# A change to a kernel

A Trainium2 kernel in raw Bass. Each change is traced through the code before it is run; then its result is given, and at the end why.

## The inputs

From the reference program:

~~~python
D_MODEL = 1024
BATCH = 1
SEQ = 256
DEPTH = 1
D_INNER = D_MODEL
M_WIDTH = D_INNER // 2
M_HEADS = 4
M_HEAD_DIM = M_WIDTH // M_HEADS
H_WIDTH = D_INNER - M_WIDTH
H_GROUPS = 8
HYENA_ORDER = 2
N_DIR = 2
CHUNK = 128
FILTER_EMB = 33
FILTER_HIDDEN = 64
N_SIN = 3
DECAY_TARGET = 1e-2
FAST_DECAY_PCT = 0.3
SLOW_DECAY_PCT = 1.5
D_FF = 4 * D_MODEL
N_GATE = 2 * N_DIR * M_HEADS
EPS = 1e-6
OFF_MQ = 0
OFF_MK = OFF_MQ + M_WIDTH
OFF_HV = OFF_MK + M_WIDTH
OFF_HX1 = OFF_HV + H_WIDTH
OFF_HX2 = OFF_HX1 + H_WIDTH
N_CONV = OFF_HX2 + H_WIDTH
OFF_MV = N_CONV
OFF_MO = OFF_MV + M_WIDTH
OFF_GATE = OFF_MO + M_WIDTH
N_IN = OFF_GATE + N_GATE
MIX_WIDTH = D_MODEL
ATTN_WIDTH = MIX_WIDTH // 2
POOL_WIDTH = MIX_WIDTH - ATTN_WIDTH
N_HEADS = 8
HEAD_DIM = ATTN_WIDTH // N_HEADS
DILATED_BRANCHES = ((128, 1), (512, 4), (2048, 16))
MAX_SPAN = 2048
Q_BLOCK = 128
POOL_WINDOWS = (2, 4, 8, 16)
POOL_GROUP = POOL_WIDTH // len(POOL_WINDOWS)
PEER_HEADS = 8
PEER_NKEYS = 128
N_MOD = 6
def setup_inputs(seed=0):
    out = dict(first_inputs(seed))
    for name, value in second_inputs(seed + 1).items():
        if name != "x":
            out[name + "_2"] = value
    return out
def setup_inputs(seed=0):
    import zlib
    import numpy as np
    out = dict(_drawn_inputs(seed))
    spreads = {}
    factors = {'b_ada_2': 7.25, 'norm1_g_2': 7.321, 'pool_scale_2': 5.168, 'norm2_g_2': 4.818}
    for name, (base, spread) in spreads.items():
        noise = np.random.default_rng([zlib.crc32(name.encode()), seed]).standard_normal(out[name].shape)
        drawn = base * np.exp(spread * noise) if base else spread * noise
        out[name] = __import__('jax').numpy.asarray(drawn.astype(out[name].dtype))
    for name, factor in factors.items():
        out[name] = (out[name] * factor).astype(out[name].dtype)
    return out
~~~

## The kernel

This version passes the check below. Parts that the changes do not touch are left out, as marked.

~~~python
import math
from contextlib import ExitStack
import numpy as np
import concourse.bass as bass
import concourse.mybir as mybir
P = 128
T = 256
TT = T // P
D = 1024
DC = D // P
FF = 4 * D
HALF = 512
HC = HALF // P
M_HEADS = 4
FILTER_EMB, FILTER_HIDDEN = 33, 64
A_HEADS, A_DIM = 8, 64
HEAD_ORDER = (0, 2, 4, 6, 1, 3, 5, 7)
BRANCHES = ((128, 1), (512, 4), (2048, 16))
WINDOWS = (2, 4, 8, 16)
# ... lines 20 to 25 stand in the diff
LOWEST = -3.0e38
BESIDE = 36
GROUP = 4
RING = 4
TILE = D
F32 = mybir.dt.float32
F32R = mybir.dt.float32r
U32 = mybir.dt.uint32
ALU = mybir.AluOpType
ACT = mybir.ActivationFunctionType
# ... lines 36 to 38 left out
for _name, _n in (("conv", 20), ("ogate", 4), ("value", 4), ("out", 8), ("mlp_in", 32), ("mlp_out", 32),
                  ("qk", 8), ("pool_in", 4), ("value2", 4), ("out2", 8), ("peer_q", 16)):
    STREAM[_name] = _at
    _at += _n
N_TILES = _at
COLS = {}
_at = 0
for _name, _n in (("norm_mix_pre", DC), ("norm_mix_post", DC), ("norm_mlp_pre", DC), ("norm_mlp_post", DC),
                  ("tap0", 20), ("tap1", 20), ("tap2", 20), ("conv_b", 20), ("mlstm_norm", HC),
                  ("hyena_norm", HC), ("norm1", DC), ("pool_scale", HC), ("norm2", DC), ("final", DC),
                  ("b_ada", N_MOD * DC), ("c", DC), ("b_gates", 1), ("filt_b", 3), ("filt_freq", 3)):
    COLS[_name] = _at
    _at += _n
# ... lines 52 to 58 stand in the diff
CONST1 = {}
# ... lines 60 to 66 stand in the diff
COUNT_AT = A_HEADS * P + A_HEADS * T
ATT_COLS = COUNT_AT + HC * T
class Queue:
    def __init__(self, engine, sem):
        self.engine, self.sem, self.n, self.i, self.per = engine, sem, 32, None, 0
        engine.sem_inc(sem, self.n)
    def after(self, *steps):
        for sem, value in steps:
            self.engine.wait_ge(sem, value)
    def mark(self, instruction):
        instruction.then_inc(self.sem, 1)
        self.n += 1
        return (self.sem, self.n if self.i is None else self.n + self.i * self.per)
    def enter(self, i, per):
        self.i, self.per, self.first = i, per, self.n
    def again(self, i):
        self.i, self.n = i, self.first
    def leave(self, trips):
        assert self.n == self.first + self.per, (self.n - self.first, self.per)
        self.n = self.first + trips * self.per
        self.i = None
        return (self.sem, self.n)
    def before(self, nth):
        assert self.first + nth > self.per
# ... lines 91 to 96 stand in the diff
          fbias_d, poolw_d, keys_d, out_d):
    ctx = ExitStack()
    with ctx:
        def sem(name):
            return ctx.enter_context(nc.semaphore(name))
        def sb(name, shape, stack=ctx, dt=F32):
            return stack.enter_context(nc.sbuf_tensor(name, [P, *shape], dt))
        PE = Queue(nc.tensor, sem("pe_steps"))
        VE = Queue(nc.vector, sem("vector_steps"))
        SE = Queue(nc.scalar, sem("scalar_steps"))
        GP = Queue(nc.gpsimd, sem("gpsimd_steps"))
        banks = [ctx.enter_context(nc.psum_tensor(f"bank{n}", [P, 512], F32)) for n in range(8)]
        freed = {}
        def free(*numbers):
            PE.after(*(freed[b] for b in numbers if b in freed))
# ... lines 112 to 117 left out
        rstd = sb("rstd", [T])
        mod = sb("mod", [N_MOD * DC])
        gain = sb("gain", [DC])
        table_out = sb("table_out", [8])
        before_peer = ctx.enter_context(ExitStack())
        sumsq = sb("sumsq", [T], before_peer)
        square = sb("square", [RING, T], before_peer)
        def col(name, c=0, n=1, rows=P):
            return cols[0:rows, COLS[name] + c:COLS[name] + c + n]
        def col_at(name, c):
            return cols[:, bass.ds(c + COLS[name], 1)]
# ... lines 129 to 135 stand in the diff
            engine.dma_start(out, in_).then_inc(s, 16)
            return (s, 16)
        tables = [0]
        def load_table(function):
            n = tables[0]
            tables[0] += 1
            SE.mark(nc.scalar.activation(table_out[:, n:n + 1], eps_col, function))
        tile_loaded = [sem(f"tile_loaded{k}") for k in range(RING)]
        half_used = sem("half_used")
        nc.tensor.sem_inc(half_used, 2 * RING)
# ... lines 146 to 152 left out
        half_rounded, half_split = sem("half_rounded"), sem("half_split")
        whole = [0]
        def split(k, j, beside=None):
# ... lines 156 to 160 left out
            for half in range(2):
                at = slice(half * HALF, (half + 1) * HALF)
                nc.scalar.wait_ge(*used(j - 2, half))
                nc.scalar.copy(w_hi[:, k % 2, at], ring[:, k, at]).then_inc(half_rounded, 1)
# ... lines 165 to 167 left out
                nc.vector.tensor_tensor(w_lo[:, k % 2, at], ring[:, k, at], w_hi[:, k % 2, at],
# ... lines 169 to 175 left out
        def product3(out, k, j, rhs, first=True, last=True, inputs=None):
            for half in range(2):
                PE.after(parts_of(j, half), *(inputs[half:half + 1] if inputs else ()))
                for c in range(half * DC // 2, (half + 1) * DC // 2):
                    at = slice(c * P, (c + 1) * P)
# ... lines 181 to 185 left out
        def product(out, k, j, rhs, first=True, last=True):
# ... lines 187 to 193 left out
        def into_parts(src, at, ready):
            SE.after(*ready)
            s = SE.mark(nc.scalar.copy(h_hi[:, at:at + 2, :], src))
            VE.after(s)
            return VE.mark(nc.vector.tensor_tensor(h_lo[:, at:at + 2, :], src, h_hi[:, at:at + 2, :],
                                                   ALU.subtract))
        def linear(name, n, evict, queues, beside=None, last=False, inputs=None):
# ... lines 201 to 203 left out
            def trip(i, follow=True):
# ... lines 205 to 211 left out
                for k in range(RING):
                    j = base + i * RING + k
                    q, nth = evict.frees[k]
# ... lines 215 to 227 left out
            steps = [q.leave(trips) for q, _ in queues]
# ... lines 229 to 240 left out
        def copied_layer(name, n, dst, squares=False, last=False, inputs=None):
            evict = Evict(dst, squares)
            queues = [(SE, evict.steps * RING)] + ([(GP, RING)] if squares else [])
            return linear(name, n, evict, queues, last=last, inputs=inputs)
        def values(name, v_sb, scale=None):
# ... lines 246 to 249 left out
            for k in range(RING):
                split((k + 1) % RING, base + k + 1)
                for c in (2 * k, 2 * k + 1):
                    PE.after(parts_of(base + k, c % 2))
                    at = slice((c % 2) * HALF, (c % 2 + 1) * HALF)
# ... lines 255 to 264 left out
        def inverse_root(summed, bank, width=D):
            SE.after(summed)
            root = freed[bank] = SE.mark(nc.scalar.activation(rstd[:, :], banks[bank][:, 0:T], ACT.Sqrt,
                                                              bias=eps_col, scale=1.0 / width))
# ... lines 269 to 282 left out
        def chunk_square(src, c, bank, ready, square=square):
# ... lines 284 to 294 left out
        def part_chunk(src, c, gain, ready, shift=None):
            SE.after(ready)
            rounded = SE.mark(nc.scalar.activation(h_hi[:, c, :], src[:, c, :], ACT.Identity,
                                                   scale=1.0 if gain is None else gain,
                                                   bias=0.0 if shift is None else shift))
            VE.after(rounded)
            if shift is None:
                rest = nc.vector.scalar_tensor_tensor(h_lo[:, c, :], src[:, c, :], gain, h_hi[:, c, :], ALU.mult,
                                                      ALU.subtract)
            else:
                rest = nc.vector.scalar_tensor_tensor(h_lo[:, c, :], src[:, c, :], shift, h_hi[:, c, :], ALU.add,
                                                      ALU.subtract)
            return VE.mark(rest)
        def residual_chunk(y, c, gain):
            GP.after(VE.mark(nc.vector.scalar_tensor_tensor(y[:, c, :], y[:, c, :], gain, rstd[:, :], ALU.mult,
                                                            ALU.mult)))
            return GP.mark(nc.gpsimd.tensor_tensor(xT[:, c, :], xT[:, c, :], y[:, c, :], ALU.add))
        def adaptive_parts(tmp, normed, shift):
            VE.after(normed)
            steps = []
            for c in range(DC):
                s = VE.mark(nc.vector.scalar_tensor_tensor(tmp[:, c, :], xT[:, c, :], gain[:, c:c + 1], rstd[:, :],
                                                           ALU.mult, ALU.mult))
                if c:
                    steps.append(part_chunk(tmp, c - 1, None, products, modulation(shift, c - 1)))
                products = s
            steps.append(part_chunk(tmp, DC - 1, None, products, modulation(shift, DC - 1)))
            return [steps[DC // 2 - 1], steps[DC - 1]]
        def modulation(n, c):
            return mod[:, n * DC + c:n * DC + c + 1]
        def adaptive_gain(name, scale):
            return VE.mark(nc.vector.scalar_tensor_tensor(gain[:, :], mod[:, scale * DC:(scale + 1) * DC], 1.0,
                                                          col(name, 0, DC), ALU.add, ALU.mult))
        loaded_x = load(nc.sync, "x", xT[:, :, :], x_d)
        loaded_const = load(nc.scalar, "const", const[:, :], const_d)
        loaded_cols = load(nc.scalar, "cols", cols[:, :], cols_d)
        nc.sync.wait_ge(*loaded_x)
        for q in (SE, PE, VE, GP):
            q.after(loaded_cols, loaded_const, loaded_x)
# ... lines 334 to 340 stand in the diff
            gate_w = sb("gate_w", [DC, 16], one)
            gates = sb("gates", [T], one)
            f1 = sb("f1", [FILTER_HIDDEN], one)
            f23 = sb("f23", [2, FILTER_HIDDEN], one)
            hid = sb("hid", [T], one)
            turns = sb("turns", [T], one)
            kb = sb("kb", [2, TT, HALF], one)
            kf = sb("kf", [2, TT, HALF], one)
            ks = sb("ks", [2, TT, HALF], one)
# ... lines 350 to 355 left out
            def c1v(name, n, rows=P):
                return c1[0:rows, CONST1[name]:CONST1[name] + n]
            window = c1v("window", TT * HALF).rearrange("p (a n) -> p a n", a=TT)
            fwd_cos = c1v("fwd_cos", TT * T).rearrange("p (a n) -> p a n", a=TT)
            fwd_sin = c1v("fwd_sin", TT * T).rearrange("p (a n) -> p a n", a=TT)
            fwd_cos_a = c1v("fwd_cos_a", TT * P).rearrange("p (a n) -> p a n", a=TT)
            fwd_sin_a = c1v("fwd_sin_a", TT * P).rearrange("p (a n) -> p a n", a=TT)
            inv_cos = c1v("inv_cos", TT * T).rearrange("p (a n) -> p a n", a=TT)
            inv_sin = c1v("inv_sin", TT * T).rearrange("p (a n) -> p a n", a=TT)
            dir_mask = c1v("dir_mask", TT * 2 * T).rearrange("p (a d n) -> p a (d n)", a=TT, d=2)
            scratch = sb("scratch", [DC, T], one)
            for n in range(2):
                at = slice(n * RING, (n + 1) * RING)
                s = SE.mark(nc.scalar.activation(scratch[:, at, :], xT[:, at, :], ACT.Square))
            VE.after(s)
            for n in (4, 2):
                VE.after(VE.mark(nc.vector.tensor_tensor(scratch[:, 0:n, :], scratch[:, 0:n, :],
                                                         scratch[:, n:2 * n, :], ALU.add)))
            s = VE.mark(nc.vector.tensor_tensor(sumsq[:, :], scratch[:, 0, :], scratch[:, 1, :], ALU.add))
            steps = [part_chunk(xT, c, col("norm_mix_pre", c), loaded_x) for c in range(DC)]
            h_ready = [steps[DC // 2 - 1], steps[DC - 1]]
            split(0, 0)
            GP.after(h_ready[1])
            whole_ready = GP.mark(nc.gpsimd.tensor_tensor(scratch[:, :, :], h_hi[:, :, :], h_lo[:, :, :], ALU.add))
            normed = inverse_rms(4, s)
            VE.after(normed)
            def filter_layer(n, lhsT, rhs, ready):
                H = FILTER_HIDDEN
                PE.after(*ready)
                free(5)
# ... lines 386 to 388 left out
                s = VE.mark(nc.vector.tensor_scalar(h, banks[5][0:H, 0:T], col("filt_b", n, rows=H),
                                                    col("filt_freq", n, rows=H), ALU.add, ALU.mult))
                freed[5] = s
                magic = 1.5 * 2.0**23
                VE.after(s)
                s = VE.mark(nc.vector.tensor_scalar(w, h, 1.0 / (2 * math.pi), magic, ALU.mult, ALU.add))
                VE.after(s)
                s = VE.mark(nc.vector.tensor_scalar(w, w, -magic, None, ALU.add))
                c_1, c_2 = 6.28125, 0.0019350051879882812
                for part in (c_1, c_2, 2 * math.pi - c_1 - c_2):
                    VE.after(s)
                    s = VE.mark(nc.vector.scalar_tensor_tensor(h, w, -part, h, ALU.mult, ALU.add))
# ... lines 401 to 404 left out
            def input_gates():
                PE.after(whole_ready, loaded_gw)
                free(6)
                for c in range(DC):
                    mm = nc.tensor.matmul(banks[6][0:16, 0:T], gate_w[:, c, :], scratch[:, c, :], start=c == 0,
                                        stop=c == DC - 1)
                VE.after(PE.mark(mm))
                s = freed[6] = VE.mark(nc.vector.tensor_tensor(gates[0:16, :], banks[6][0:16, 0:T], rstd[0:16, :],
                                                               ALU.mult))
                SE.after(s)
# ... lines 415 to 439 stand in the diff
            free(5)
            for t in range(TT):
                mm = nc.tensor.matmul(banks[5][:, t:t + 1], rstd[0:1, t * P:(t + 1) * P], ones[0:1, 0:1],
                                      start=True, stop=True)
            rstd_col = sb("rstd_col", [TT], one)
            VE.after(PE.mark(mm))
            rstd_col_ready = freed[5] = VE.mark(nc.vector.tensor_copy(rstd_col[:, :], banks[5][:, 0:TT]))
            gates_ready = input_gates()
            filt = filter_layer(1, f23[0:FILTER_HIDDEN, 0, :], hid[0:FILTER_HIDDEN, :], [filt])
            base = STREAM["ogate"]
            for k in range(RING):
                fetch(k, base + k, tiles_d[base + k:base + k + 1])
                free(k)
# ... lines 453 to 455 left out
                s = freed[k] = VE.mark(nc.vector.tensor_tensor(og[:, k, :], banks[k][:, 0:T], rstd[:, :], ALU.mult))
                SE.after(s)
                og_ready = SE.mark(nc.scalar.activation(og[:, k, :], og[:, k, :], ACT.Sigmoid))
            qk_ready = SE.mark(nc.scalar.activation(cv[:, 12:20, :], cv[:, 12:20, :], ACT.Silu))
            filt = filter_layer(2, f23[0:FILTER_HIDDEN, 1, :], hid[0:FILTER_HIDDEN, :], [filt])
            PE.after(og_ready)
            SE.after(rstd_col_ready)
            v_ready = values("value", v_sb, rstd_col)
            rows = {n: sb(n, [2, T], one) for n in ("lf", "row_a", "csum", "cgate", "peak", "negm")}
            def row(name):
                return rows[name][0:M_HEADS, :, :]
            PE.after(gates_ready)
            free(4, 5)
            for kind in range(4):
                bank = banks[4 + kind % 2]
                mm = nc.tensor.matmul(bank[0:M_HEADS, (kind // 2) * T:(kind // 2 + 1) * T],
                                      const[0:16, CONST["ident"] + 4 * kind:CONST["ident"] + 4 * kind + 4],
                                      gates[0:16, :], start=True, stop=True)
            gates_rows = PE.mark(mm)
            def bank_row(b):
                return banks[b][0:M_HEADS, :].rearrange("p (d t) -> p d t", d=2)
            SE.after(gates_rows)
            s = SE.mark(nc.scalar.activation(row("row_a"), bank_row(5), ACT.Abs))
            SE.after(s)
            s = SE.mark(nc.scalar.activation(row("row_a"), row("row_a"), ACT.Exp, scale=-1.0))
            SE.after(s)
            s = SE.mark(nc.scalar.activation(row("row_a"), row("row_a"), ACT.Ln, bias=1.0))
            VE.after(s)
            s = VE.mark(nc.vector.scalar_tensor_tensor(row("lf"), bank_row(5), 0.0, row("row_a"), ALU.min,
# ... lines 485 to 491 stand in the diff
                s = VE.mark(nc.vector.tensor_tensor_scan(along("csum", d), scan_ones, along("lf", d), 0.0,
                                                         ALU.mult, ALU.add))
            VE.after(s)
            s = VE.mark(nc.vector.tensor_tensor(row("cgate"), bank_row(4), row("csum"), ALU.subtract))
            VE.after(s)
            cgate_ready = freed[4] = s
            for d in range(2):
                s = VE.mark(nc.vector.tensor_tensor_scan(along("peak", d), along("cgate", d), along("cgate", d),
                                                         0.0, ALU.max, ALU.max))
# ... lines 501 to 506 left out
            free(6)
            for d in range(2):
                for t in range(TT):
                    at = (d * TT + t) * M_HEADS
                    mm = nc.tensor.transpose(banks[6][:, at:at + M_HEADS],
                                             rows["cgate"][0:M_HEADS, d, t * P:(t + 1) * P],
                                             const[0:M_HEADS, CONST["ident"]:CONST["ident"] + M_HEADS])
            mm = PE.mark(mm)
            ccol = sb("ccol", [2 * TT * M_HEADS], one)
            VE.after(mm)
            ccol_ready = freed[6] = VE.mark(nc.vector.tensor_copy(ccol[:, :], banks[6][:, 0:2 * TT * M_HEADS]))
            fbias_s = sem("loaded_fbias")
            PE.after(filt)
            for order in range(2):
                for d, dst in ((0, kf), (1, kb)):
                    for t in range(TT):
                        b = 2 * d + t
                        free(b)
                        w = (d * 2 + order) * HALF
                        mm = PE.mark(nc.tensor.matmul(banks[b][:, :], hid[0:FILTER_HIDDEN, t * P:(t + 1) * P],
                                                      f4[0:FILTER_HIDDEN, w:w + HALF], start=True, stop=True))
                        VE.after(mm)
                        s = freed[b] = VE.mark(nc.vector.tensor_tensor(dst[:, order, t, :], banks[b][:, :],
# ... lines 530 to 548 left out
            for o in range(2):
                for f in range(TT):
                    at = slice(f * P, (f + 1) * P)
# ... lines 552 to 567 left out
            yr = cv[:, 0:HC, :].rearrange("p (a b) n -> p a (b n)", a=TT)
            yi = cv[:, HC:DC, :].rearrange("p (a b) n -> p a (b n)", a=TT)
            prod = sb("prod", [TT, HALF], one)
            def multiply_spectra(z, order, ready):
                PE.after(*ready)
                free(0, 1, 2, 3)
                done = []
                for f in range(TT):
                    at = slice(f * P, (f + 1) * P)
# ... lines 577 to 600 left out
            parts = sb("parts", [2 * T], one)
            hm = mixT[:, 0:HC, :]
            def mlstm_head(h):
# ... lines 604 to 606 left out
                for t in range(TT):
                    mm = nc.tensor.matmul(scores[:, t * T:(t + 1) * T], cv[:, 16 + h, t * P:(t + 1) * P],
                                          cv[:, 12 + h, :], start=True, stop=True)
                sel = c1v("head_rows", M_HEADS * P, M_HEADS)[:, h * P:(h + 1) * P]
                nc.tensor.matmul(peaks[:, :], sel, rows["peak"][0:M_HEADS, :, :], start=True, stop=True)
                mm = PE.mark(nc.tensor.matmul(negms[:, :], sel, rows["negm"][0:M_HEADS, :, :], start=True,
# ... lines 613 to 615 left out
                for t in range(TT):
                    s = freed[5] = VE.mark(nc.vector.tensor_tensor(k_tok[:, t, :], peaks[:, :], dir_mask[:, t, :],
                                                                   ALU.add))
                    SE.after(s)
                    for d in range(2):
                        at = (d * TT + t) * M_HEADS + h
                        e = SE.mark(nc.scalar.activation(k_tok[:, t, d * T:(d + 1) * T],
                                                         k_tok[:, t, d * T:(d + 1) * T], ACT.Exp,
                                                         bias=ccol[:, at:at + 1]))
                    VE.after(e)
                    s = VE.mark(nc.vector.scalar_tensor_tensor(
                        k_tok[:, t, :].rearrange("p (d n) -> p d n", d=2),
                        scores[:, t * T:(t + 1) * T].unsqueeze(1).to_broadcast([P, 2, T]), float(P) ** -0.5,
                        k_tok[:, t, :].rearrange("p (d n) -> p d n", d=2), ALU.mult, ALU.mult))
                g = freed[6] = SE.mark(nc.scalar.activation(guard[:, :], negms[:, :], ACT.Exp))
                PE.after(s)
                for t in range(TT):
                    mm = nc.tensor.matmul(den[:, :], ones, k_tok[:, t, :], start=t == 0, stop=t == TT - 1)
                summed = PE.mark(mm)
                for t in range(TT):
                    mm = nc.tensor.matmul(scores[:, :], v_sb[:, t, h * P:(h + 1) * P], k_tok[:, t, :],
                                          start=t == 0, stop=t == TT - 1)
                nums = PE.mark(mm)
                VE.after(summed, g)
                s = VE.mark(nc.vector.scalar_tensor_tensor(parts[:, :], den[:, :], -1.0, guard[:, :], ALU.mult,
                                                           ALU.max))
                VE.after(s)
                s = VE.mark(nc.vector.tensor_tensor(parts[:, :], den[:, :], parts[:, :], ALU.max))
                VE.after(s)
                freed[7] = s
                s = VE.mark(nc.vector.reciprocal(parts[:, :], parts[:, :]))
# ... lines 647 to 654 stand in the diff
            for t in range(TT):
                at = slice(t * P, (t + 1) * P)
                free(t)
                for n, (mat, y) in enumerate(((inv_cos, yr), (inv_sin, yi))):
                    for f in range(TT):
                        mm = nc.tensor.matmul(banks[t][:, :], mat[:, f, at], y[:, f, :], start=n + f == 0,
                                              stop=n + f == TT)
                mm = PE.mark(mm)
                VE.after(mm)
                z_ready = freed[t] = VE.mark(nc.vector.tensor_tensor(zx[:, 0, t, :], banks[t][:, :], zx[:, 1, t, :],
                                                                     ALU.mult))
# ... lines 666 to 720 stand in the diff
            steps, parts, lag = [], [], 2
            for c in range(DC + lag):
                if c < DC:
                    steps.append(residual_chunk(yT, c, col("norm_mix_post", c)))
                if c >= lag:
                    parts.append(part_chunk(xT, c - lag, col("norm_mlp_pre", c - lag), steps[c - lag]))
                    summed = chunk_square(xT, c - lag, 5, steps[c - lag])
            normed = inverse_root(summed, 5)
            h_ready = [parts[DC // 2 - 1], parts[DC - 1]]
            mix_done = normed
        with ExitStack() as two:
            ff_hi, ff_lo = (sb(n, [FF // P, T], two, F32R) for n in ("ff_hi", "ff_lo"))
            yT = sb("yT2", [DC, T], two)
            scratch = sb("scratch2", [DC, T], two)
            NQ = N_MOD * D // (2 * RING)
# ... lines 736 to 738 left out
            ada_loaded = [sem(f"ada_loaded{b}") for b in range(RING)]
            SE.after(mix_done)
            VE.after(SE.mark(nc.scalar.activation(sc[:, :], col("c", 0, DC), ACT.Silu)))
            load_table(ACT.Sqrt)
            GP.after(mix_done)
            VE.after(GP.mark(nc.gpsimd.memset(acc[:, :], 0.0)))
            begun = SE.last()
            def added(half, b):
                return VE.before(b + 1 if half else 2 * b + 2)
            def ada_load(half, i, b):
# ... lines 749 to 751 left out
                nc.sync.dma_start(ada_w[b][:, :], ada_d[bass.ds(i, 1), :, q * NQ:(q + 1) * NQ]
                                  .rearrange("a p n -> p (a n)")).then_inc(ada_loaded[b], 16)
            def ada_add(half, i, b):
# ... lines 755 to 757 left out
                dst = acc[:, q * NQ:(q + 1) * NQ]
                VE.mark(nc.vector.scalar_tensor_tensor(dst, ada_w[b][:, :], sc[:, bass.ds(i, 1)], dst,
# ... lines 760 to 778 left out
            steps = linear("mlp_in", FF // P, Relu2(), [(SE, RING), (VE, 2 * RING), (GP, 2 * RING)],
# ... lines 780 to 785 left out
            with nc.Fori(0, DC) as i:
# ... lines 787 to 793 left out
                for k in range(RING):
                    j = base + i * RING + k
                    split((k + 1) % RING, j + 1)
                    product3(banks[4][:, 0:T], k, j, lambda c: (ff_hi[:, k * DC + c, :], ff_lo[:, k * DC + c, :]),
                             first=k == 0, last=k == RING - 1)
# ... lines 799 to 802 left out
            y_ready = freed[4] = SE.leave(DC)
            summed = GP.leave(DC)
# ... lines 805 to 813 left out
            steps = []
            for c in range(DC):
                steps.append(residual_chunk(yT, c, col("norm_mlp_post", c)))
                summed = chunk_square(xT, c, 4, steps[c])
# ... lines 818 to 822 left out
            h_ready = adaptive_parts(scratch, inverse_root(summed, 4), 0)
        with ExitStack() as three:
# ... lines 825 to 827 left out
            sums = [sb(f"sums{b}", [PAD + T], three) for b in range(2)]
            mixed = sb("mixed", [HC, T], three)
            mixT = sb("mixT2", [DC, T], three)
            scratch = sb("scratch3", [DC, T], three)
# ... lines 832 to 857 left out
            for g in range(HC):
                src = up[:, g, :]
                for n in range(g + 1):
                    dst, w = sums[n % 2], 2**n
# ... lines 862 to 864 left out
                    src = dst[:, :]
                at = COUNT_AT + g * T
# ... lines 867 to 884 left out
            for t in range(TT):
                S = (t + 1) * P
                per_bank = 512 // S
                p = probs[:, :, 0:S]
                bias = att[:, (A_HEADS * P if t else 0):(A_HEADS * P if t else 0) + A_HEADS * S].rearrange(
# ... lines 890 to 931 left out
                for n, h in enumerate(HEAD_ORDER):
                    lo = A_DIM * (h % 2)
                    bank, at = out_banks[h // 4], (h // 2 % 2) * T + t * P
# ... lines 935 to 946 left out
            class AddGated:
                frees = [(VE, k + 1) for k in range(RING)]
                def __call__(self, k, chunk, psum, done):
                    VE.after(done)
                    dst = xT[:, bass.ds(chunk, 1), :]
# ... lines 952 to 957 left out
            x_ready, _, summed = linear("out2", DC, AddGated(), [(VE, RING), (SE, RING), (GP, RING)])
            VE.after(x_ready, adaptive_gain("norm2", 4))
            h_ready = adaptive_parts(scratch, inverse_rms(5, summed), 3)
# ... lines 961 to 969 left out
        left = view(112, 2 * PEER_HEADS, NKEYS)
# ... lines 971 to 975 left out
        with ExitStack() as four:
# ... lines 977 to 1042 left out
            for t in range(TT):
                src = score if t == 0 else second
# ... lines 1045 to 1050 left out
                first = v4[:, :, 0, :].unsqueeze(3).to_broadcast([P, PEER_HEADS, TOPK, TOPK])
# ... lines 1052 to 1109 left out
        BODY = 4
# ... lines 1111 to 1114 left out
        def gated_rows(b, at, wait_for):
# ... lines 1116 to 1127 left out
        per = GROUP + 2
        trips = T // (BODY * GROUP)
        with nc.Fori(0, trips) as i:
# ... lines 1131 to 1134 left out
            for b in range(BODY):
                at = i * (BODY * GROUP) + b * GROUP
# ... lines 1137 to 1143 left out
                made2 = SE.mark(nc.scalar.activation(hot2[b][:, :, :], hot2[b][:, :, :], ACT.Relu, scale=-1.0,
                                                     bias=1.0))
# ... lines 1146 to 1153 left out
                dst = acts[:, :, bass.ds(at, GROUP)]
# ... lines 1155 to 1161 left out
        zeros = cst("zeros", HALF)
# ... lines 1163 to 1167 left out
        def split_acts(k, n):
            src = acts[:, bass.ds(n, 1), :]
# ... lines 1170 to 1184 left out
        def product_of_half_banks(k, j, gates):
            for half in range(2):
                PE.after(parts_of(j, half))
                for c in range(half * DC // 2, (half + 1) * DC // 2):
                    at = slice(c * P, (c + 1) * P)
                    out = banks[c // 2][:, (c % 2) * T:(c % 2 + 1) * T]
                    for w, g in ((w_hi, gates[0]), (w_hi, gates[1]), (w_lo, gates[0])):
                        mm = nc.tensor.matmul(out, w[:, k % 2, at], g, start=False, stop=False,
# ... lines 1193 to 1197 left out
        for b in range(4):
            mm = nc.tensor.matmul(banks[b][:, :], zeros[:, 0:P], zeros, start=False, stop=True,
# ... lines 1200 to 1202 left out
        for c in range(DC):
            x_ready = VE.mark(nc.vector.scalar_tensor_tensor(
                xT[:, c, :], banks[c // 2][:, (c % 2) * T:(c % 2 + 1) * T], mod[:, 5 * DC + c:5 * DC + c + 1],
                xT[:, c, :], ALU.mult, ALU.add))
            summed = chunk_square(xT, c, 4, x_ready, acts[:, 2 * DC:2 * DC + RING, :])
        VE.after(inverse_root(summed, 4))
        outT = acts[:, 0:DC, :]
        stored = sem("stored")
        for c in range(DC):
            out_ready = VE.mark(nc.vector.scalar_tensor_tensor(outT[:, c, :], xT[:, c, :], col("final", c),
                                                               rstd[:, :], ALU.mult, ALU.mult))
# ... lines 1214 to 1216 left out
        nc.sync.wait_ge(stored, 16 * DC // 2)
def constants():
    def pack(table, n_cols, parts):
        out = np.zeros((P, n_cols), np.float32)
        for name, a in parts.items():
            a = np.asarray(a, np.float64).astype(np.float32)
            out[:a.shape[0], table[name]:table[name] + a.shape[1]] = a
        return out
    lanes = np.arange(P)
    tok = np.arange(T)
# ... lines 1227 to 1234 stand in the diff
    f32 = np.float32
    bands = (FILTER_EMB - 1) // 2
    t = np.linspace(0.0, 1.0, T, dtype=f32)
    ang = (f32(2.0 * math.pi) * tok.astype(f32) / f32(T))[:, None]
    f = np.linspace(1e-4, bands - 1, bands, dtype=f32)[None, :]
    phase = (f * ang).astype(np.float64)
    emb = np.concatenate([t[:, None], np.cos(phase), -np.sin(phase)], axis=1).T
    deltas = np.linspace(math.log(1e-2) / 1.5, math.log(1e-2) / 0.3, HALF, dtype=f32)
    window = np.exp(-t[:, None].astype(np.float64) * np.abs(deltas))
    def by_tile(a):
        return a.reshape(TT, P, -1).transpose(1, 0, 2).reshape(P, -1)
    theta = 2 * math.pi * ((tok[:, None] * tok[None, :]) % (2 * T)) / (2 * T)
    alt = (-1.0) ** tok
    cos, sin = np.cos(theta), -np.sin(theta)
# ... lines 1249 to 1252 left out
    inv_cos, inv_sin = 2 * cos.T / (2 * T), 2 * sin.T / (2 * T)
    inv_cos[0] = 1.0 / (2 * T)
    inv_sin[0] = alt / (2 * T)
    mask = np.zeros((TT, P, 2, T))
    for n in range(TT):
        key = n * P + lanes[:, None]
        mask[n, :, 0] = np.where(key <= tok, 0, NEG)
        mask[n, :, 1] = np.where(key >= tok, 0, NEG)
    const1 = pack(CONST1, N_CONST1, {
# ... lines 1262 to 1268 stand in the diff
        S = (n + 1) * P
        dist = (n * P + lanes[:, None]) - np.arange(S)[None, :]
        times = sum(((dist >= 0) & (dist <= w) & (dist % d == 0)).astype(np.float64) for w, d in BRANCHES)
        kept = np.log(np.maximum(times, 1))
        for h in HEAD_ORDER:
            slope = 2.0 ** (-8.0 * (h + 1) / A_HEADS)
            att.append(np.where(times > 0, kept - slope * dist, NEG))
    counts = np.stack([1.0 / np.minimum(tok + 1, w) for w in WINDOWS])
    att.append(np.tile(counts.reshape(1, -1), (P, 1)))
    return const, const1, np.concatenate(att, axis=1).astype(np.float32)
def kernel(**inputs):
    import concourse.bacc as bacc
    from concourse.bass_utils import run_bass_kernel_spmd
    a = {k: np.asarray(v) for k, v in inputs.items()}
    def by_chunk(w):
        return w.reshape(DC, P, -1, P).transpose(2, 1, 0, 3).reshape(-1, P, TILE)
    def by_rows(w):
        return w.reshape(RING, 2, P, HALF).transpose(0, 2, 1, 3).reshape(RING, P, TILE)
    w = a["w_in"]
    conv = np.r_[1024:1536, 1536:2048, 2048:2560, 0:512, 512:1024]
    w2 = a["w_in_2"][0]
    mlp_out = a["w_mlp_out"].reshape(4, DC, P, DC, P).transpose(3, 0, 2, 1, 4).reshape(-1, P, TILE)
    tiles = np.concatenate([
# ... lines 1292 to 1294 left out
    cols = np.zeros((P, N_COLS), np.float32)
    def put(name, v, rows=P):
        v = v.reshape(-1, rows).T
        cols[:rows, COLS[name]:COLS[name] + v.shape[1]] = v
    for name, key in (("norm_mix_pre", "norm_mix_pre"), ("norm_mix_post", "norm_mix_post"),
                      ("norm_mlp_pre", "norm_mlp_pre"), ("norm_mlp_post", "norm_mlp_post"),
                      ("mlstm_norm", "mlstm_norm_w"), ("hyena_norm", "hyena_norm_w"), ("norm1", "norm1_g_2"),
# ... lines 1302 to 1328 left out
    args = [nc.dram_tensor(k, v.shape, F32, kind="ExternalInput").ap() for k, v in arrays.items()]
    args.append(nc.dram_tensor("out", (P, DC, T), F32, kind="ExternalOutput").ap())
# ... lines 1331 to 1333 left out
~~~

## The check

Each version is built for the chip and then run in the instruction-level simulator with its race detector on. The run must end, and the outputs must be finite and agree with the reference within bounds. A version can fail by a data race, a semaphore race, a deadlock, NaN or inf, wrong values, a read of memory that it has not written, or a refusal by the build. The simulator fills memory that was never written with NaN and refuses most reads of bytes that still belong to an earlier tile.

## Change 1, to the kernel above

~~~diff
--- before.py
+++ after.py
@@ -20,6 +20,7 @@
 PAD = 16
 PEER_HEADS, NKEYS, TOPK = 8, 128, 16
 SLOTS = PEER_HEADS * TOPK
+GROUPS = 8
 N_MOD = 6
 EPS = 1e-6
 NEG = -1e30
@@ -52,7 +53,7 @@
 N_COLS = _at
 CONST = {}
 _at = 0
-for _name, _n in (("ident", P), ("ones", P), ("ones_half", P), ("iota", P), ("eps", 1), ("zeros", HALF)):
+for _name, _n in (("ident", P), ("ones", P), ("iota", P), ("eps", 1), ("zeros", HALF)):
     CONST[_name] = _at
     _at += _n
 N_CONST = _at
@@ -60,7 +61,8 @@
 _at = 0
 for _name, _n in (("emb", T), ("window", TT * HALF), ("fwd_cos", TT * T), ("fwd_sin", TT * T),
                   ("fwd_cos_a", TT * P), ("fwd_sin_a", TT * P), ("inv_cos", TT * T), ("inv_sin", TT * T),
-                  ("dir_mask", TT * 2 * T), ("head_rows", M_HEADS * P), ("scan_ones", T)):
+                  ("dir_mask", TT * 2 * T), ("head_rows", M_HEADS * P),
+                  ("head_sums", HC * GROUPS), ("group_sums", HC * GROUPS), ("group_rows", HC * P)):
     CONST1[_name] = _at
     _at += _n
 N_CONST1 = _at
@@ -91,6 +93,8 @@
         return (self.sem, self.i * self.per + (self.first + nth - self.per))
     def last(self):
         return (self.sem, self.n)
+    def here(self, nth):
+        return (self.sem, self.i * self.per + (self.first + nth))
     def last_at(self, back=0):
         return (self.sem, self.i * self.per + (self.n + back))
 def build(nc, x_d, tiles_d, u_d, v_d, ada_d, cols_d, const_d, const1_d, att_d, gate_w_d, f1_d, f23_d, f4_d,
@@ -129,7 +133,7 @@
         def cst(name, n, rows=P):
             return const[0:rows, CONST[name]:CONST[name] + n]
         ident, ones = cst("ident", P), cst("ones", P)
-        ones_half, iota = cst("ones_half", P), cst("iota", P)
+        iota = cst("iota", P)
         eps_col = cst("eps", 1)
         def load(engine, name, out, in_):
             s = sem("loaded_" + name)
@@ -334,7 +338,8 @@
         load_table(ACT.Sqrt)
         with ExitStack() as one:
             c1 = sb("const1", [N_CONST1], one)
-            cv = sb("cv", [20, T], one)
+            cv_room = sb("cv", [1 + 20, T], one)
+            cv = cv_room[:, 1:1 + 20, :]
             v_sb = sb("v_sb", [TT, HALF], one)
             og = sb("og", [HC, T], one)
             mixT = sb("mixT", [DC, T], one)
@@ -415,25 +420,30 @@
                 return SE.mark(nc.scalar.activation(gates[0:16, :], gates[0:16, :], ACT.Identity,
                                                     bias=col("b_gates", rows=16)))
             scaled = square
+            def taps(k, at, ready):
+                dst, z = cv_room[:, bass.ds(at, 1), :], scaled[:, k:k + 1, :]
+                SE.after(ready)
+                s = SE.mark(nc.scalar.activation(dst, z, ACT.Identity, bias=col_at("conv_b", at - 1),
+                                                 scale=col_at("tap1", at - 1)))
+                VE.after(s)
+                right, left = dst[:, :, 1:T], dst[:, :, 0:T - 1]
+                s = VE.mark(nc.vector.scalar_tensor_tensor(right, z[:, :, 0:T - 1], col_at("tap0", at - 1), right,
+                                                           ALU.mult, ALU.add))
+                VE.after(s)
+                return VE.mark(nc.vector.scalar_tensor_tensor(left, z[:, :, 1:T], col_at("tap2", at - 1), left,
+                                                              ALU.mult, ALU.add))
             class Conv:
                 frees = [(VE, 3 * k + 1) for k in range(RING)]
                 def __call__(self, k, chunk, psum, done):
-                    dst, z = cv[:, bass.ds(chunk, 1), :], scaled[:, k:k + 1, :]
-                    VE.after(done, VE.before(3 * k + 3))
-                    s = VE.mark(nc.vector.tensor_tensor(scaled[:, k, :], psum, rstd[:, :], ALU.mult))
-                    SE.after(s)
-                    s = SE.mark(nc.scalar.activation(dst, z, ACT.Identity, bias=col_at("conv_b", chunk),
-                                                     scale=col_at("tap1", chunk)))
-                    VE.after(s)
-                    right, left = dst[:, :, 1:T], dst[:, :, 0:T - 1]
-                    s = VE.mark(nc.vector.scalar_tensor_tensor(right, z[:, :, 0:T - 1], col_at("tap0", chunk),
-                                                               right, ALU.mult, ALU.add))
-                    VE.after(s)
-                    return VE.mark(nc.vector.scalar_tensor_tensor(left, z[:, :, 1:T], col_at("tap2", chunk), left,
-                                                                  ALU.mult, ALU.add))
+                    VE.after(done, VE.before(3 * k + 6) if k < RING - 1 else VE.here(3))
+                    VE.mark(nc.vector.tensor_tensor(scaled[:, k, :], psum, rstd[:, :], ALU.mult))
+                    taps((k - 1) % RING, chunk, VE.here(3 * k - 2) if k else VE.before(3 * RING - 2))
+            VE.after(VE.mark(nc.vector.memset(scaled[:, RING - 1, :], 0.0)))
             convolved = linear("conv", 20, Conv(), [(SE, RING), (VE, 3 * RING)], inputs=h_ready)
-            PE.after(*convolved)
-            SE.after(*convolved)
+            VE.after(VE.last())
+            convolved = taps(RING - 1, 20, VE.last())
+            PE.after(convolved)
+            SE.after(convolved)
             VE.after(loaded_c1)
             PE.after(loaded_c1, loaded_f1, loaded_f23, loaded_f4)
             filt = filter_layer(0, f1[0:FILTER_EMB, :], c1v("emb", T, FILTER_EMB), [])
@@ -485,7 +495,7 @@
                                                        ALU.subtract))
             freed[5] = s
             VE.after(s)
-            scan_ones = c1v("scan_ones", T, M_HEADS)
+            scan_ones = ones[0:M_HEADS, 0:1].to_broadcast([M_HEADS, T])
             def along(name, d):
                 return rows[name][0:M_HEADS, 0, :] if d == 0 else rows[name][0:M_HEADS, 1, ::-1]
             for d in range(2):
@@ -647,8 +657,9 @@
                 VE.after(s, nums)
                 s = freed[4] = VE.mark(nc.vector.tensor_tensor(parts[:, :], scores[:, :], parts[:, :], ALU.mult))
                 VE.after(s)
-                out = VE.mark(nc.vector.tensor_tensor(hm[:, h, :], parts[:, 0:T], parts[:, T:2 * T], ALU.add))
-                return out
+                VE.after(VE.mark(nc.vector.tensor_tensor(hm[:, h, :], parts[:, 0:T], parts[:, T:2 * T], ALU.add)),
+                         og_ready)
+                return VE.mark(nc.vector.tensor_tensor(hm[:, h, :], hm[:, h, :], og[:, h, :], ALU.mult))
             s4 = multiply_spectra(zx[:, 0, :, :], 0, [zx_ready])
             mlstm_head(0)
             PE.after(s4)
@@ -666,55 +677,69 @@
             mlstm_head(1)
             s4 = multiply_spectra(zx[:, 0, :, :], 1, [z_ready])
             mlstm_head(2)
+            hm_ready = mlstm_head(3)
+            load_table(ACT.Sqrt)
+            group_root = {"head": rows["lf"][:, 0, :], "group": rows["row_a"][:, 0, :]}
+            def add_group_squares(name, bank, src, c, sq, ready):
+                SE.after(ready)
+                PE.after(SE.mark(nc.scalar.activation(sq[:, c, :], src[:, c, :], ACT.Square)))
+                sums = c1v(name + "_sums", HC * GROUPS)[:, c * GROUPS:(c + 1) * GROUPS]
+                if c == 0:
+                    free(bank)
+                return PE.mark(nc.tensor.matmul(banks[bank][0:GROUPS, 0:T], sums, sq[:, c, :], start=c == 0,
+                                                stop=c == HC - 1))
+            def inverse_roots(name, bank, summed, n):
+                SE.after(summed)
+                root = group_root[name][0:GROUPS, :]
+                freed[bank] = SE.mark(nc.scalar.activation(root, banks[bank][0:GROUPS, 0:T], ACT.Sqrt,
+                                                           bias=eps_col[0:GROUPS, :], scale=1.0 / n))
+                VE.after(freed[bank])
+                return VE.mark(nc.vector.reciprocal(root, root))
+            def group_normalise(name, src, dst_at, room, gain_name, ready):
+                PE.after(ready)
+                free(room, room + 1)
+                steps = []
+                for c in range(HC):
+                    mm = nc.tensor.matmul(banks[room + c // 2][:, (c % 2) * T:(c % 2 + 1) * T],
+                                          c1v("group_rows", HC * P, GROUPS)[:, c * P:(c + 1) * P],
+                                          group_root[name][0:GROUPS, :], start=True, stop=True)
+                    if c % 2:
+                        steps.append(PE.mark(mm))
+                for b in range(2):
+                    VE.after(steps[b])
+                    for c in (2 * b, 2 * b + 1):
+                        s = VE.mark(nc.vector.scalar_tensor_tensor(
+                            mixT[:, dst_at + c, :], src[:, c, :], col(gain_name, c),
+                            banks[room + b][:, (c % 2) * T:(c % 2 + 1) * T], ALU.mult, ALU.mult))
+                    freed[room + b] = s
+                    at = dst_at + 2 * b
+                    done = into_parts(mixT[:, at:at + 2, :], at, [s])
+                return done
+            for c in range(HC):
+                summed = add_group_squares("head", 6, hm, c, square, hm_ready)
+            heads_root = inverse_roots("head", 6, summed, HALF // M_HEADS)
             PE.after(s4)
             zT = scratch[:, 4:8, :]
-            for c in range(HC):
-                dst = banks[c][:, 0:T]
-                free(c)
-                for n, (mat, y) in enumerate(((inv_cos, yr), (inv_sin, yi))):
-                    for f in range(TT):
-                        mm = nc.tensor.matmul(dst, y[:, f, c * P:(c + 1) * P], mat[:, f, :], start=n + f == 0,
-                                              stop=n + f == TT)
-                mm = PE.mark(mm)
-                VE.after(mm)
-                z_ready = freed[c] = VE.mark(nc.vector.tensor_tensor(zT[:, c, :], dst, cv[:, 8 + c, :], ALU.mult))
-            mlstm_head(3)
-            load_table(ACT.Sqrt)
-            VE.after(VE.last(), og_ready)
-            hm_ready = VE.mark(nc.vector.tensor_tensor(hm[:, :, :], hm[:, :, :], og[:, :, :], ALU.mult))
-            sq4 = scratch[:, 0:4, :]
-            def group_norm(src, sums, n_group, dst, gain_name, ready, before):
-                SE.after(*ready, *before)
-                s = SE.mark(nc.scalar.activation(sq4, src, ACT.Square))
-                PE.after(s)
-                free(0, 1)
-                for c in range(HC):
-                    mm = nc.tensor.matmul(banks[c // 2][:, (c % 2) * T:(c % 2 + 1) * T], sums, sq4[:, c, :],
-                                          start=True, stop=True)
-                mm = PE.mark(mm)
-                SE.after(mm)
-                for b in range(2):
-                    s = freed[b] = SE.mark(nc.scalar.activation(sq4[:, 2 * b:2 * b + 2, :],
-                                                     banks[b][:, :].rearrange("p (a n) -> p a n", a=2), ACT.Sqrt,
-                                                     bias=eps_col, scale=1.0 / n_group))
-                VE.after(s)
-                s = VE.mark(nc.vector.reciprocal(sq4, sq4))
-                VE.after(s)
-                for c in range(HC):
-                    s = VE.mark(nc.vector.scalar_tensor_tensor(dst(c), src[:, c, :], col(gain_name, c), sq4[:, c, :],
-                                                               ALU.mult, ALU.mult))
-                return s
-            s = group_norm(zT, ones_half, HALF // 8, lambda c: mixT[:, HC + c, :], "hyena_norm", [z_ready], [])
-            for c in (0, 2):
-                into_parts(mixT[:, HC + c:HC + c + 2, :], HC + c, [s])
-            mix_ready = group_norm(hm, ones, HALF // M_HEADS, lambda c: mixT[:, c, :], "mlstm_norm",
-                                   [hm_ready], [s])
-            for c in (0, 2):
-                mix_ready = into_parts(mixT[:, c:c + 2, :], c, [mix_ready])
-            PE.after(mix_ready)
+            z_ready = []
+            for c in range(HC + 1):
+                if c < HC:
+                    dst = banks[c][:, 0:T]
+                    free(c)
+                    for n, (mat, y) in enumerate(((inv_cos, yr), (inv_sin, yi))):
+                        for f in range(TT):
+                            mm = nc.tensor.matmul(dst, y[:, f, c * P:(c + 1) * P], mat[:, f, :], start=n + f == 0,
+                                                  stop=n + f == TT)
+                    VE.after(PE.mark(mm))
+                    freed[c] = VE.mark(nc.vector.tensor_tensor(zT[:, c, :], dst, cv[:, 8 + c, :], ALU.mult))
+                    z_ready.append(freed[c])
+                if c:
+                    summed = add_group_squares("group", 7, zT, c - 1, scratch, z_ready[c - 1])
+            heads_done = group_normalise("head", hm, 0, 4, "mlstm_norm", heads_root)
+            groups_root = inverse_roots("group", 7, summed, HALF // GROUPS)
+            h_ready = [heads_done, group_normalise("group", zT, HC, 0, "hyena_norm", groups_root)]
             yT = cv[:, 0:DC, :]
             clear_sumsq()
-            y_ready, summed = copied_layer("out", DC, yT, squares=True)
+            y_ready, summed = copied_layer("out", DC, yT, squares=True, inputs=h_ready)
             VE.after(y_ready)
             normed = inverse_rms(4, summed)
             VE.after(normed)
@@ -1227,8 +1252,12 @@
     rows = np.zeros((M_HEADS, M_HEADS, P))
     for h in range(M_HEADS):
         rows[h, h] = 1
+    group = (np.arange(HALF) // (HALF // GROUPS)).reshape(HC, P)
+    group_rows = (np.arange(GROUPS)[:, None] == group.reshape(-1)) * 1.0
+    group_sums = np.stack([group[c][:, None] == np.arange(GROUPS) for c in range(HC)], axis=1).reshape(P, -1)
+    head_sums = np.tile((np.arange(HC)[:, None] == np.arange(GROUPS) // 2).reshape(1, -1), (P, 1))
     const = pack(CONST, N_CONST, {
-        "ident": np.eye(P), "ones": np.ones((P, P)), "ones_half": (lanes[:, None] // 64 == lanes // 64) * 1.0,
+        "ident": np.eye(P), "ones": np.ones((P, P)),
         "iota": np.tile(lanes, (P, 1)), "eps": np.full((P, 1), EPS),
         "zeros": np.zeros((P, HALF)),
     })
@@ -1262,7 +1291,8 @@
         "emb": emb, "window": by_tile(window), "fwd_cos": by_tile(cos), "fwd_sin": by_tile(sin_nyq),
         "fwd_cos_a": by_tile(cos_nyq), "fwd_sin_a": by_tile(sin_a), "inv_cos": by_tile(inv_cos),
         "inv_sin": by_tile(inv_sin), "dir_mask": mask.transpose(1, 0, 2, 3).reshape(P, -1),
-        "head_rows": rows.reshape(M_HEADS, -1), "scan_ones": np.ones((P, T)),
+        "head_sums": head_sums, "group_sums": group_sums, "group_rows": group_rows,
+        "head_rows": rows.reshape(M_HEADS, -1),
     })
     att = []
     for n in range(TT):
~~~

### Trace

1. Hunks in order.
   - `GROUPS = 8`; `ones_half` leaves CONST.
   - CONST1 loses `scan_ones` and gains `head_sums`, `group_sums` (32 columns each) and `group_rows` (512).
   - `Queue.here` is added.
   - `cv` becomes slots 1 to 20 of `cv_room` [21, T].
   - `Conv` now runs the taps one chunk late, through `taps`. `scaled` (= `square`) slot 3 gets a memset, and a final `taps(RING - 1, 20, ...)` is added.
   - The scan takes a broadcast of `ones`.
   - `mlstm_head` multiplies by `og`.
   - The norms now use 8-row sums in banks 6 and 7 and spread them back through banks 4, 5 and 0, 1.
   - `out` takes `inputs=h_ready`; host tables follow.

2. Space. CONST1 grows by 576 - 256 = 320 columns (1280 B) and `cv` by 1024 B; `ones_half` frees 512 B. `mlstm_head` and the norm block add no new buffer. Growth is about 1.8 KB per partition; the total cannot be formed from the printed lines.

3. Conv counts. Each k makes three VE marks: `scaled` write 3k+1, then taps 3k+2 and 3k+3. That is 12 per trip, matching `(VE, 3 * RING)`; SE makes one per k, matching RING. `frees = (VE, 3k+1)` still names the read of the bank.

4. Which product does a tap read? At k=1, slot 0 was written at mark 1, and `VE.here(3 * k - 2)` gives 1. At k=3 slot 2 is mark 7, and here(7) agrees. At k=0 slot 3 was written by the previous trip's mark 10, and `VE.before(3 * RING - 2)` is before(10). For a middle trip i=2 this is first + 24 + 10 - 12 = first + 22, which is trip 1's tenth mark. Steady state is right.

5. Is a slot overwritten while taps still read it? Slot k (k<3) is read at step k+1 of the previous trip, ending at mark 3k+6, which `VE.before(3 * k + 6)` names; k=2 gives 12. Slot 3 is read at k=0 of the same trip, ending at mark 3, and here(3) covers it. The SE read precedes those taps through `VE.after(s)`. Closed.

6. First trip, k=0. `taps(3, 0, VE.before(10))` has SE read `scaled[:, 3:4, :]` into `cv_room[:, 0]`. Who wrote slot 3? Only `VE.mark(nc.vector.memset(scaled[:, RING - 1, :], 0.0))`. Let that mark have value N. It is the last VE mark before `linear`, so `enter` sets `first` = N. The SE wait is then 0 * 12 + N + 10 - 12 = N - 2. That lies below N, so the semaphore wait does not cover the memset. The mark before it (N - 1) is at the latest the reciprocal of `inverse_rms`, since `VE.after(normed)` precedes.

7. Does the wrapper `VE.after(VE.mark(memset))` close it? `after` calls `self.engine.wait_ge` on the vector engine, so only VE waits. SE gets nothing from it.

8. Does SE reach the memset by another chain? Before this activation SE runs the square-root of `inverse_root` (which precedes the reciprocal, hence precedes the memset) and the rounding copies of `split`. The printed waits there are `nc.scalar.wait_ge(*used(j - 2, half))`. `half_used` is raised by the tensor engine, with 2 * RING given at the start, and for tiles 0 and 1 j-2 is negative, so these initial increments serve. Even a wait on PE's use of tile 0 would not help: tile 0's low half was computed by VE in `split(0, 0)` before the memset, and `h_ready` is also earlier. The remaining lines of `split` and `trip` are left out, but SE is likely not far enough ahead before this activation for a use of tile 1 to be required.

9. Does the VE part of the same evict help? `VE.mark(... scaled[:, k, :] ...)` has value N + 1 and does follow the memset, but the SE wait inside `taps` asks for N - 2, not N + 1. The VE taps wait for SE, the opposite direction. The Trainium skill's architecture page says the engines run in parallel with their own instruction streams and synchronise only through semaphores. So the memset write (VE) and the activation read (SE) of slot 3 are unordered. The result lands in the spare slot `cv_room[:, 0]`, yet the access itself is a race.

10. Could loop entry order them? `nc.Fori` is used with semaphore values computed from i (`self.i * self.per`), and the semaphores continue across trips. Nothing printed shows a barrier at entry.

11. Columns at chunk -1: `col_at("conv_b", -1)` is column COLS["conv_b"] - 1, the last tap2 column. `tap0` - 1 falls in `norm_mlp_post`. In range. The last tap, at=20, uses column 19 and `VE.last()` after `leave`, which covers slot 3's mark. Closed.

12. Scan operand: `ones[0:M_HEADS, 0:1].to_broadcast([M_HEADS, T])` reads loaded constants on partitions 0 to 3, value 1. Same values as `scan_ones`.

13. Group tables. `head_sums` for chunk c has columns g with g//2 == c, so rows 2c and 2c+1 each hold head c's full sum over 128. `group_sums` selects 64 lanes each. `group_rows` sends row g to its 64 lanes. Scales 1/128 and 1/64 match the old 1/n. Values are right.

14. Buffers and banks in the norm. `rows["lf"]` and `rows["row_a"]` were last read by VE before the scans' products that the later heads rest on. `square` was last read by taps finished before `convolved`. Bank 6 is freed by `g`, bank 7 by the den maximum, and banks 4 and 5 by the last head. `free(room, room + 1)` covers them. The `group` squares go to `scratch` slots 0 to 3 and `zT` to 4 to 7. The `og` product waits `og_ready`. These close.

15. Out layer: `inputs[half:half + 1]` takes `heads_done` for chunks 0 to 3 and the group mark for 4 to 7, both from `into_parts`. Closed.

16. Weighing: counts, WAR waits, tables and banks hold. The remaining fault is step 6, on every schedule: SE's first read of `scaled` slot 3 waits for N - 2 while the memset is N. In time the memset probably lands first, so values would likely be finite, and the race detector is forecast to report first.

Verdict before the run: it fails with a data race (chance of passing: 12 in 100).

### Result

The version read memory that it had not written, or went out of bounds.

~~~text
RuntimeError: Attempt to read data for sbuf tensor square (id: 19) accessed memory that's uninitialized
~~~

## Trying a fix

Step 6 found it. The message's `square` is `scaled`, whose slot 3 holds no earlier write; SE, waiting for N - 2, reads it before VE's `memset`, mark N, fills it. SE must wait for the memset once, before `linear`; the trips' own `VE.before(3 * RING - 2)` is right.

~~~diff
--- before.py
+++ after.py
@@ -439,5 +439,7 @@
                     VE.mark(nc.vector.tensor_tensor(scaled[:, k, :], psum, rstd[:, :], ALU.mult))
                     taps((k - 1) % RING, chunk, VE.here(3 * k - 2) if k else VE.before(3 * RING - 2))
-            VE.after(VE.mark(nc.vector.memset(scaled[:, RING - 1, :], 0.0)))
+            zeroed = VE.mark(nc.vector.memset(scaled[:, RING - 1, :], 0.0))
+            VE.after(zeroed)
+            SE.after(zeroed)
             convolved = linear("conv", 20, Conv(), [(SE, RING), (VE, 3 * RING)], inputs=h_ready)
             VE.after(VE.last())
~~~

SE now stands behind mark N before its first `taps` activation, so slot 3 is filled when it is read. No mark is added, so trip counts and `before` values stay. The memset needs only SE steps issued earlier, so no cycle of waits forms. The spare slot `cv_room[:, 0]` takes finite values. The main risk is a fault in the group norms or the out layer that the early stop hid. Chance of passing: 83 in 100.

The patched version passed the check.

The run confirms that the scalar engine lacked a wait for the memset. It says nothing of a chip, where the patched version was not run. The patch cures the fault; the scalar engine's later work, `linear`'s rounding copies included, can no longer pass the memset. Moving the memset before the `part_chunk` calls, whose vector marks would then follow it, is another place. "Holds no earlier write" could not be proved from the printed lines, since lines are left out; the message, gone once the scalar engine waits for the memset, bears it out.

## Why change 1 failed

The rule, from the Trainium skill's architecture page, is that engines synchronise only through semaphores: a wait on the vector engine's own queue does not by itself hold the scalar engine, which must wait for a semaphore step ordered at or after the memset.

Before the change, `Conv` wrote `scaled[:, k, :]` and `SE.after(s)` waited for that same write, on the first trip too.

On a chip (not run) the code indicates no harm to the output. The early read lands in `cv_room[:, 0]`, outside `cv = cv_room[:, 1:1 + 20, :]`. The vector taps of that step stay in the same slot, and slot 3 is rewritten only after `VE.here(3)`.

The trace in hindsight. Steps 6 to 9 found the missing order; step 16 went wrong: "In time the memset probably lands first". No timing was traced for that, and the printed code does not support it. The memset stands on the vector queue behind `VE.after(normed)`, and nothing printed in `taps` makes the scalar engine wait for the matmul's `done`. With no write to slot 3 seen before the memset, an early read meets the uninitialised-memory check, so a read of unwritten memory deserved to rank first, ahead of the data race of the verdict.

Step 8 also leans on left-out lines of `split` and `trip` when it says how far the scalar engine may run ahead; the result fits its conclusion, but the printed lines do not prove it. The counts of steps 3 to 5 stand on recount, and the patched version passed with them unchanged.

To carry over. When a loop is skewed so that its first trip reads a slot set up beforehand, compute the first trip's wait value and check that the reading engine, not only the writing one, waits for the set-up mark or for a step ordered after it. If that slot was never written earlier, a lost order can appear as an uninitialised read.
